# Hybrid encoder layer: windowed attention, state-space scan, memory attention and projections

A Trainium2 kernel in Tile, and a series of changes to it. Each change is traced through the code, then its result is given.

Weight rows are loaded from DRAM, split into an F32R high part `h` and a remainder `l`, and multiplied on the Tensor engine against resident activation quads `cur["H", q]` and `cur["L", q]`, with three matmuls per row and output tile into the `acc` PSUM tiles. Between weight rows `run` advances generators in two lanes: attention and memory work in lane 0, state-space work in lane 1. `tc.issue_after` keeps the instructions of each step behind the instructions named in `marks` on the same engine. Intermediate results pass through DRAM tiles such as `z_d`, `q_d` and `oT_d`. Small pools with tagged slots hold the work tiles, and semaphores generated from recorded tile accesses order the engines.

## The inputs

The reference program's inputs, by name, type and shape:

~~~text
x_prompt: float32 [1, 256, 2048]
x_sample: float32 [1, 1024, 2048]
mem_prompt: float32 [1, 256, 2048]
mem_sample: float32 [1, 256, 2048]
norm_g: float32 [1, 2048]
w_in: float32 [1, 2048, 4896]
conv_w: float32 [1, 5, 1536]
conv_b: float32 [1, 1536]
dt_bias: float32 [1, 2, 16]
a_log: float32 [1, 2, 16]
d_skip: float32 [1, 16]
ssd_norm_g: float32 [1, 1024]
q_norm_g: float32 [1, 64]
k_norm_g: float32 [1, 64]
sink: float32 [1, 8]
mem_norm_g: float32 [1, 2048]
w_mem_kv: float32 [1, 2048, 1024]
mq_norm_g: float32 [1, 128]
mk_norm_g: float32 [1, 128]
w_out: float32 [1, 2048, 2048]
~~~

## The kernel

This version passes the check below. Parts that the changes do not touch are left out, as marked.

~~~python
import math
from collections import deque
from contextlib import ExitStack
import concourse.bass as bass
import concourse.tile as tile
from concourse import mybir
from concourse.masks import make_identity
from concourse._compat import with_exitstack
F32 = mybir.dt.float32
F32R = mybir.dt.float32r
BF16 = mybir.dt.bfloat16
I32 = mybir.dt.int32
U32 = mybir.dt.uint32
AF = mybir.ActivationFunctionType
ALU = mybir.AluOpType
AX = mybir.AxisListType
P = 128
D = 2048
KT = D // P
NT = 10
NS = 8
EPS = 1e-6
HP = (30, 100, 100)
MR = ((1.9, 0), (1.9, 0))
SCR = 1024
CH, WB, RB, WA, WBB = 4, 3, 4, 5, 4
RBB = 4
RATES = ({'kv': (4.0, 1.0), 'z1': (2.2, 1.7)},
         {'kv': (1.5, 1.5), 'x': (2.1, 2.15), 'q': (2.25, 2.5), 'za': (2.15, 2.5), 'z0': (2.1, 2.5),
          'z1': (2.1, 2.55), 'mq': (2.0, 2.7), 'zm': (1.75, 2.75), 'o': (2.15, 2.4)})
FAR = 1e30
UNITS = (0, 8, 1, 9, 2, 10, 3, 11, 4, 12, 5, 13, 6, 7)
PAIRS = ('za0', 'za1', 'zm0', 'zm1', 'y0', 'y1', 'm0', 'm1', 'x0', 'x1', 'x2', 'x3', 'x4', 'x5')
C_X, C_Z, C_DT, C_Q, C_K, C_V, C_ZA, C_MQ, C_ZM = 0, 1536, 2560, 2592, 3104, 3232, 3360, 3872, 4384
R_G, R_MG, R_SG, R_CB, R_CW, R_N = 0, 16, 32, 40, 52, 112
# ... lines 36 to 42 left out
):
    nc = tc.nc
    V, A, G, T, S = nc.vector, nc.scalar, nc.gpsimd, nc.tensor, nc.sync
    x_prompt, x_sample, mem_prompt, mem_sample = x_prompt[0], x_sample[0], mem_prompt[0], mem_sample[0]
    def xrow(t):
        return x_sample[t * P:(t + 1) * P] if t < NS else x_prompt[(t - NS) * P:(t - NS + 1) * P]
    def mrow(i):
        return mem_sample[i * P:(i + 1) * P] if i < 2 else mem_prompt[(i - 2) * P:(i - 1) * P]
    cp = ctx.enter_context(tc.tile_pool(name="cp", bufs=1))
    xp = ctx.enter_context(tc.tile_pool(name="xp", bufs=1))
    wp = ctx.enter_context(tc.tile_pool(name="wp", bufs=3))
    rp = ctx.enter_context(tc.tile_pool(name="rp", bufs=2))
    ev = ctx.enter_context(tc.tile_pool(name="ev", bufs=2))
    sm = ctx.enter_context(tc.tile_pool(name="sm", bufs=2))
    early, beside = ExitStack(), ExitStack()
    fin = early.enter_context(tc.tile_pool(name="early", bufs=1))
    acc = ctx.enter_context(tc.tile_pool(name="acc", bufs=5, space=bass.MemoryType.PSUM))
    mix = ctx.enter_context(tc.tile_pool(name="mix", bufs=3, space=bass.MemoryType.PSUM))
    dr = ctx.enter_context(tc.tile_pool(name="dr", bufs=1, space=bass.MemoryType.DRAM))
    def const(shape, name, dtype=F32):
        return cp.tile(shape, dtype, tag=name, name=name)
    def lconst(shape, name, dtype=F32):
        return cl.tile(shape, dtype, tag=name, name=name)
    def psum(name):
        return mix.tile([P, 512], F32, tag="mix", name=name)
# ... lines 68 to 74 left out
    whole = rp.tile([P, 640], F32, tag="ch", name="whole", bufs=CH)[:, :P]
# ... lines 76 to 79 left out
    def dram(shape, name):
        return dr.tile(shape, F32, tag=name, name=name)
# ... lines 82 to 96 left out
    mv_d = dram([P, 4, 512], "mv_d")
    def rsqrt(dst, src, scale, n):
        G.tensor_scalar(out=dst, in0=src, scalar1=scale, scalar2=EPS, op0=ALU.mult, op1=ALU.add)
        G.tensor_tensor(out=dst, in0=dst, in1=mhalf[:, :n], op=ALU.pow)
    def hv(ap, n=8):
        return ap.rearrange("p (h d) -> p h d", h=n)
    def hb(ap, n, d):
        return ap.unsqueeze(2).broadcast_to([P, n, d])
    lanes = (deque(), deque())
    turn = [0]
    done = set()
    def queue(lane, fn, ts):
        for t in ts:
            lanes[lane].append(((fn.__name__, t), fn(t)))
    marks = []
    def step(lane):
        name, gen = lane[0]
        try:
            with ExitStack() as st:
                for ins in marks:
                    st.enter_context(tc.issue_after(ins))
                next(gen)
        except StopIteration:
            lane.popleft()
            done.add(name)
# ... lines 122 to 131 left out
    def need(fn, ts):
        for t in ts:
            while (fn.__name__, t) not in done:
                step(next(x for x in lanes if any(nm == (fn.__name__, t) for nm, _ in x)))
# ... lines 136 to 139 left out
    def new_quad(q):
        cur["H", q] = xp.tile([P, 4, 640], F32R, tag=f"xH{q}", name=f"xH{q}")
        cur["L", q] = xp.tile([P, 4, 640], F32R, tag=f"xL{q}", name=f"xL{q}")
    def fill_direct(q, j, src, gain=None, n=640, norm=False):
        ch = rp.tile([P, 640], F32, tag="ch", name="chd", bufs=CH)[:, :n]
# ... lines 145 to 149 left out
        if norm:
            V.scalar_tensor_tensor(out=ch, in0=ch, scalar=gain, in1=rbc[1], op0=ALU.mult, op1=ALU.mult)
            gain = None
        if gain is None:
# ... lines 154 to 158 left out
        yield
    def wsplit(raw, h, l):
        a = A.activation(h, raw, AF.Copy)
        b = V.tensor_sub(l, raw, h.bitcast(F32))
        marks[:] = a.ins, b.ins
    def w_laid(src, n):
        def load(k, raw):
            S.dma_start(raw, src[k])
        return load, n
    def laid_in(name):
        o, n, tok_ = W_AT[name]
        flat = w_in_laid[o:o + D * n]
        return flat.rearrange("(k p c) -> k p c", p=P, c=n if tok_ else 512)
    def w_in_rows(name):
        return w_laid(laid_in(name), W_AT[name][1])
    def w_mem_rows(c):
        return w_laid(w_mem_laid[c], 512)
    def w_out_rows(c):
        return w_laid(w_out_laid[c], 512)
    TURNED = [4 * q + m for q in (0, 2, 1, 3) for m in range(4)]
    PAIRED = [k + 8 * i for k in range(8) for i in range(2)]
    def block_tok(w, nt, evac, before_last=None, feats=range(KT), places=range(KT)):
        load, n = w
        ps = [acc.tile([P, 512], F32, tag="acc", name="acc") for _ in range(nt)]
        hls = {}
        for k in range(KT):
            raw = wp.tile([P, 512], F32, tag="wraw", name="wraw", bufs=RB)
            load(feats[k], raw[:, :n])
            with tc.high_priority(offset=HP[2]):
                h = wp.tile([P, 512], F32R, tag="wh", name="wh", bufs=WB)
                l = wp.tile([P, 512], F32R, tag="wl", name="wl", bufs=WB)
                wsplit(raw[:, :n], h[:, :n], l[:, :n])
            hls[k] = h, l
            if k == KT - 2:
                continue
            if k == KT - 1 and before_last is not None:
                before_last(k)
            for t in range(nt):
                for k_ in ((k - 1, k) if k == KT - 1 else (k,)):
                    q, m = divmod(places[k_], 4)
                    h, l = hls[k_]
                    sh = cur["H", q][:, m, t * P:(t + 1) * P]
                    sl = cur["L", q][:, m, t * P:(t + 1) * P]
                    T.matmul(ps[t][:, :n], sh, h[:, :n], start=(k_ == 0), stop=False)
                    T.matmul(ps[t][:, :n], sh, l[:, :n], start=False, stop=False)
                    T.matmul(ps[t][:, :n], sl, h[:, :n], start=False, stop=(k_ == KT - 1))
                if k == KT - 1:
                    with tc.high_priority(offset=HP[0]):
                        evac(t, ps[t])
            if k == KT - 1:
                yield k - 1
            yield k
    def block_feat(name, evac):
        ps = [[acc.tile([P, 512], F32, tag="acc", name="acc") for _ in range(2)] for _ in range(2)]
        src = laid_in(name)
        hls = {}
        for kk in range(KT // 2):
            raw = wp.tile([P, 512], F32, tag="wraw", name="wraw", bufs=RB)
            S.dma_start(raw, src[kk])
            with tc.high_priority(offset=HP[2]):
                h = wp.tile([P, 2, 256], F32R, tag="wh", name="wh", bufs=WB)
                l = wp.tile([P, 2, 256], F32R, tag="wl", name="wl", bufs=WB)
                wsplit(raw, h.rearrange("p a c -> p (a c)"), l.rearrange("p a c -> p (a c)"))
            hls[kk] = h, l
            if kk == KT // 2 - 2:
                continue
            tail = kk == KT // 2 - 1
            for kks in ([(kk - 1, kk)] if tail else [(kk,)]):
                for f in range(2):
                    for k in [2 * x + j for x in kks for j in range(2)]:
                        q, m = divmod(k, 4)
                        sh, sl = [x[:, k % 2, f * P:(f + 1) * P] for x in hls[k // 2]]
                        for half in range(2):
                            c = slice(half * 320, half * 320 + 320)
                            o = ps[f][half][:, :320]
                            T.matmul(o, sh, cur["H", q][:, m, c], start=(k == 0), stop=False)
                            T.matmul(o, sh, cur["L", q][:, m, c], start=False, stop=False)
                            T.matmul(o, sl, cur["H", q][:, m, c], start=False, stop=(k == KT - 1))
                    if tail and f == 0:
                        with tc.high_priority(offset=HP[1]):
                            evac(0, ps[0])
            for k in range(2 * kks[0], 2 * kk + 2):
                yield k
        with tc.high_priority(offset=HP[1]):
            evac(1, ps[1])
    def ev_gate(c, base):
        def f(i, ps):
            z = ev.tile([P, 512], F32, tag="evt" if i % 2 else "evu", name="zs")
            A.activation(z, ps, AF.Tanh, scale=0.5)
            V.scalar_tensor_tensor(out=z, in0=z, scalar=1.0, in1=ps, op0=ALU.add, op1=ALU.mult)
            S.dma_start(z_d[c][base + i], z)
        return f
    def ev_gateT(c, grp, f0):
        def f(fc, ps):
            z = ev.tile([P, 640], F32, tag="evu", name="zs")
            for b in range(2):
                zb, p = z[:, b * 320:b * 320 + 320], ps[b][:, :320]
                A.activation(zb, p, AF.Tanh, scale=0.5)
                V.scalar_tensor_tensor(out=zb, in0=zb, scalar=1.0, in1=p, op0=ALU.add, op1=ALU.mult)
            S.dma_start(zT_d[c][grp][:, f0 + fc, :], z)
        return f
    def ev_raw(dst, base):
        def f(i, ps):
            z = ev.tile([P, 512], F32, tag="evt" if i % 2 else "evu", name="qs")
            A.activation(z, ps, AF.Copy)
            S.dma_start(dst[base + i], z)
        return f
    def ev_dtkv(base):
        def f(i, ps):
            t = base + i
            r = ev.tile([P, P], F32, tag="evt" if i % 2 else "evu", name="kraw")
            A.activation(r, ps[:, 32:160], AF.Copy)
            S.dma_start(k_d[t], r)
            V.tensor_add(dt_all[:, t, :], ps[:, :32], dtb)
            V.tensor_copy(v_all[:, i + (2 if base else 0), :], ps[:, 160:288])
        return f
    left = deque()
    def some_left():
        with ExitStack() as st:
            for ins in marks:
                st.enter_context(tc.issue_after(ins))
            left.popleft()()
    def conv_work(grp, fc, u):
# ... lines 282 to 284 left out
        def first_tap():
            c.append(ev.tile([P, 650], F32, tag="evt", name="c")[:, :n])
            A.activation(c[0], u[:, :n], AF.Identity, scale=cw[0], bias=vec[:, R_CB + fc:R_CB + fc + 1])
        def tap(k):
            if grp == 0 and k == 2:
                V.tensor_copy(carry[:, fc, :], u[:, 638:642])
            V.scalar_tensor_tensor(out=c[0], in0=u[:, k:k + n], scalar=cw[k], in1=c[0], op0=ALU.mult, op1=ALU.add)
        def silu():
            A.activation(u[:, :n], c[0], AF.Tanh)
        def last():
            V.scalar_tensor_tensor(out=u[:, :n], in0=u[:, :n], scalar=1.0, in1=c[0], op0=ALU.add, op1=ALU.mult)
            if grp == 0:
                S.dma_start(xbc_d[fc, :, 0:638], u[:, :638])
            else:
                S.dma_start(xbc_d[fc, :, 638:1024], u[:, :386])
                S.dma_start(xbc_d[fc, :, 1024:1280], u[:, 390:646])
        return [first_tap] + [lambda k=k: tap(k) for k in range(1, 5)] + [silu, last]
    def conv_two(a, b):
        def both(f, g):
            def h():
                f()
                g()
            return h
        return a[:4] + [both(a[4], b[0]), both(a[5], b[1]), a[6]] + b[2:]
    def ev_conv(grp, f0):
        us = []
        def f(fc, ps):
            fc = f0 + fc
            u = ev.tile([P, 650], F32, tag="evu", name="u")
# ... lines 314 to 323 left out
    def ev_out(c0):
        def f(t, ps):
            if t in (0, 3):
                yt = rp.tile([P, 640], F32, tag="ch", name="yt", bufs=CH)[:, :512]
            else:
                yt = ev.tile([P, 512], F32, tag="evt" if t == 2 else "evu", name="yt")
# ... lines 330 to 333 left out
    def w2(name):
        return mp.tile([P, 512], F32, tag="wa", name=name, bufs=WA)
    def ev_mk(i, ps):
        kr = ev.tile([P, 512], F32, tag="evt" if i % 2 else "evu", name="mkr")
        A.activation(kr, ps, AF.Copy)
        S.dma_start(mr_d[i], kr)
    def ev_mv(i, ps):
        o = ev.tile([P, 512], F32, tag="evt" if i % 2 else "evu", name="mvo")
        A.activation(o, ps, AF.Copy)
        S.dma_start(mv_d[:, i, :], o)
    def mk_prep(i):
# ... lines 345 to 348 left out
        ss = sm.tile([P, 4], F32, tag="s4", name="ss", bufs=4)
# ... lines 350 to 353 left out
        r = sm.tile([P, 4], F32, tag="s4", name="r", bufs=4)
# ... lines 355 to 374 left out
    def mem_values(b):
        S.dma_start(mv, mv_d[:, 2 * b:2 * b + 2, :])
        yield
        yield
        for a in range(2):
            V.tensor_scalar(out=mv[:, a, :], in0=mv[:, a, :], scalar1=rx[:, 10 + 2 * b + a:11 + 2 * b + a],
                            scalar2=None, op0=ALU.mult)
        yield
# ... lines 383 to 391 left out
    def k_fetch(t):
        r = w2("kr")[:, :P]
        S.dma_start(r, k_d[t])
        return r
    def q_fetch(t):
        q = w2("q")
        S.dma_start(q, q_d[t])
        return q
    def mq_fetch(t):
        qr = mp.tile([P, 512], F32R, tag="wa", name="mq", bufs=WA)
        if t < 5:
            S.dma_start(hv(qr.bitcast(F32), 4), mT_d[:, :, t * P:(t + 1) * P])
        else:
            S.dma_start(qr.bitcast(F32), mq_d[t])
        return qr
    fetch = {"k_prep": k_fetch, "attn": q_fetch, "mem_attn": mq_fetch}
    def taken(name, t):
        return fetched.pop((name, t)) if (name, t) in fetched else fetch[name](t)
    def fetch_next():
        name = lanes[0][1][0] if len(lanes[0]) > 1 else ("", 0)
        if name[0] in fetch:
            fetched[name] = fetch[name[0]](name[1])
    def k_prep(t):
        r = taken("k_prep", t)
        yield
        ss = sm.tile([P, 2], F32, tag="s2", name="kss", bufs=4)
# ... lines 418 to 420 left out
        rr = sm.tile([P, 2], F32, tag="s2", name="krr", bufs=4)
# ... lines 422 to 426 left out
        kh = mp.tile([P, 4, 2, 64], F32R, tag="wa", name="kh", bufs=WA)
# ... lines 428 to 443 left out
    def kv_shift():
        V.tensor_copy(kT[:, :, 0:2 * P], kT[:, :, 3 * P:5 * P].bitcast(F32))
        V.tensor_copy(kL[:, :, 0:2 * P], kL[:, :, 3 * P:5 * P].bitcast(F32))
        V.tensor_copy(v_all[:, 0:2, :], v_all[:, 3:5, :])
    def dt_prep(t0):
# ... lines 449 to 455 left out
        e, s = [mp.tile([P, 512], F32, tag="xs", name=n, bufs=2)[:, :160] for n in "es"]
        w, l = [mp.tile([P, 512], F32, tag="ya", name=n, bufs=2)[:, :160] for n in "wl"]
# ... lines 458 to 504 left out
        ps = psum("pact")
        T.transpose(ps[:, :P], ac[:, 0:128], ident)
        T.transpose(ps[:32, P:2 * P], ac[:, 128:160], ident)
        acT = wb("acT", shape=(P, 512))
        A.activation(acT[:, :P], ps[:, :P], AF.Copy)
        A.activation(acT[:32, P:2 * P], ps[:32, P:2 * P], AF.Copy)
# ... lines 511 to 513 left out
    def slot(i, name, shape, dtype=F32):
        return mp.tile([P] + shape, dtype, tag=f"lg{i}", name=name, bufs=1)
    WRITTEN = mybir.DependencyInfo(mybir.DependencyClass.Sync, mybir.DependencyReason.DATA)
    def turn_words(out, words, wrote):
        i = T.transpose(out.bitcast(F32R), words, identr)
        for w in wrote:
            tc.add_manual_dep(i.ins, w.ins.name, WRITTEN, reason="the words' writer")
    def as_words(i, name, shape):
        w = slot(i, name, shape, F32R)
        G.memset(w.bitcast(F32)[(slice(None),) + tuple(slice(n - 1, n) for n in shape)], 0.0)
        return w
    def attn(t):
        lo, hi = (0, NS) if t < NS else (NS, NT)
        k0, k1 = max(lo, t - 1), min(hi, t + 2)
        na = k1 - k0
        nk = na * P
        d0 = (k0 - (t - 1)) * P
        s0 = k0 if t < 4 else k0 - 3
        grp, ti = divmod(t, 5)
        tc_ = slice(ti * P, (ti + 1) * P)
        q = taken("attn", t)
        yield
        sq = w2("sq")
        A.activation(sq, q, AF.Square)
        ss = sm.tile([P, 8], F32, tag="s8", name="qss", bufs=4)
        V.reduce_sum(out=ss, in_=hv(sq), axis=AX.X)
        r = sm.tile([P, 8], F32, tag="s8", name="qr", bufs=4)
# ... lines 541 to 548 left out
        for b in range(2):
            qh = mp.tile([P, 4, 2, 64], F32R, tag="wa", name="qh", bufs=WA)
# ... lines 551 to 556 left out
            for a in range(4):
                T.transpose(ps[:, a * P:(a + 1) * P].bitcast(F32R), qf[:, a * P:(a + 1) * P], identr)
            o = mp.tile([P, 512], F32R, tag="qT", name="qT", bufs=2)
            A.activation(o, ps, AF.Copy)
            qT.append(o)
        z = w2("za")
        S.dma_start(hv(z, 4), zT_d[0][grp][:, :, tc_])
        yield
        ns8 = nsink.rearrange("p (v r) -> p r v", v=2)
        state_ = {}
        def scores(rr):
            lg = slot(rr, "lg", [2, 385])
            G.tensor_copy(lg[:, :, nk:nk + 1], ns8[:, rr, :].unsqueeze(2))
            nm = sm.tile([P, 2], F32, tag="m2", name="nm", bufs=10)
            for kv in range(2):
                h = 4 * kv + rr
                ps = psum("psc")
                st = qT[kv][:, rr * P:(rr + 1) * P]
                T.matmul(ps[:, :nk], st, kT[:, kv, s0 * P:s0 * P + nk], start=True, stop=False)
                T.matmul(ps[:, :nk], st, kL[:, kv, s0 * P:s0 * P + nk], start=False, stop=True)
                V.tensor_tensor_reduce(out=lg[:, kv, :nk], in0=pdist[:, d0:d0 + nk], in1=ps[:, :nk], scale=2.0 ** -(h + 1),
                                       scalar=nsink[:, h:h + 1], op0=ALU.add, op1=ALU.min, accum_out=nm[:, kv:kv + 1])
            den = sm.tile([P, 2], F32, tag="m2", name="den", bufs=10)
            for kv in range(2):
                A.activation(lg[:, kv, :nk + 1], lg[:, kv, :nk + 1], AF.Exp, scale=-1.0, bias=nm[:, kv:kv + 1],
                             accum_out=den[:, kv:kv + 1])
            V.reciprocal(out=den, in_=den)
            wrote = [V.tensor_scalar(out=lg[:, kv, :nk], in0=lg[:, kv, :nk], scalar1=den[:, kv:kv + 1], scalar2=0.5,
                                     op0=ALU.mult, op1=ALU.mult) for kv in range(2)]
            state_[rr] = wrote
        def turn_(rr):
            wrote = state_.pop(rr)
            lg = as_words(rr, "lgw", [2, 385])
            pts = []
            for kv in range(2):
                pt = psum("ppt")
                pts.append(pt)
                for a in range(na):
                    turn_words(pt[:, a * P:(a + 1) * P], lg[:, kv, a * P:(a + 1) * P], wrote[kv:kv + 1])
            pT = state_["pT", rr] = slot(rr, "pT", [2, 385])
            for kv in range(2):
                A.activation(pT[:, kv, :nk], pts[kv][:, :nk], AF.Copy)
        oT = w2("oT")
        def values():
            po = psum("po")
            for rr in range(4):
                pT = state_.pop(("pT", rr))
                for a in range(na):
                    for kv in range(2):
                        T.matmul(po[kv * 64:kv * 64 + 64, rr * P:(rr + 1) * P], v_all[:, s0 + a, kv * 64:kv * 64 + 64],
                                 pT[:, kv, a * P:(a + 1) * P], start=(a == 0), stop=(a == na - 1))
            V.tensor_mul(oT, po, z)
# ... lines 609 to 621 left out
        yield
# ... lines 623 to 628 left out
        values()
        yield
        S.dma_start(oT_d[0][grp][:, :, tc_], hv(oT, 4))
    def mem_attn(t):
        grp, ti = divmod(t, 5)
        tc_ = slice(ti * P, (ti + 1) * P)
        qr = taken("mem_attn", t)
        q = qr.bitcast(F32)
        yield
        def turned():
            ps = psum("pmq")
            for h in range(4):
                T.transpose(ps[:, h * P:(h + 1) * P].bitcast(F32R), qr[:, h * P:(h + 1) * P], identr)
            return ps
        tok_ = turned() if grp == 0 else q
        sq = w2("sq")
        A.activation(sq, tok_, AF.Square)
        ss = sm.tile([P, 4], F32, tag="s4", name="mss", bufs=4)
        V.reduce_sum(out=ss, in_=hv(sq, 4), axis=AX.X)
        r = sm.tile([P, 4], F32, tag="s4", name="mr", bufs=4)
# ... lines 649 to 651 left out
        qh = mp.tile([P, 512], F32R, tag="qT", name="mqh", bufs=2)
        A.activation(qh, feat_, AF.Copy)
        ql = mp.tile([P, 512], F32R, tag="qT", name="mql", bufs=2)
# ... lines 655 to 658 left out
        yield
        st_ = {}
        def scores(hp):
            ps = psum("pms")
            for j in range(2):
                h = 2 * hp + j
                c = slice(h * P, (h + 1) * P)
                o = ps[:, j * 256:(j + 1) * 256]
                T.matmul(o, qh[:, c], mkH[:, h, :], start=True, stop=False)
                T.matmul(o, qh[:, c], mkL[:, h, :], start=False, stop=False)
                T.matmul(o, ql[:, c], mkH[:, h, :], start=False, stop=True)
            m = sm.tile([P, 2], F32, tag="m2", name="mm", bufs=10)
            V.reduce_max(out=m, in_=hv(ps, 2), axis=AX.X)
            V.scalar_tensor_tensor(out=m, in0=m, scalar=-1.0, in1=r[:, 2 * hp:2 * hp + 2], op0=ALU.mult, op1=ALU.mult)
            pr = slot(hp, "mpr", [512])
            den = sm.tile([P, 2], F32, tag="m2", name="mden", bufs=10)
            for j in range(2):
                A.activation(pr[:, j * 256:(j + 1) * 256], ps[:, j * 256:(j + 1) * 256], AF.Exp,
                             scale=r[:, 2 * hp + j:2 * hp + j + 1], bias=m[:, j:j + 1], accum_out=den[:, j:j + 1])
            V.reciprocal(out=den, in_=den)
            wrote = []
            for j in range(2):
                c = slice(j * 256, (j + 1) * 256)
                wrote.append(V.tensor_scalar(out=pr[:, c], in0=pr[:, c], scalar1=den[:, j:j + 1], scalar2=0.5,
                                             op0=ALU.mult, op1=ALU.mult))
            st_[hp] = wrote
        def turn_(hp):
            wrote = st_[hp]
            pr = as_words(hp, "mprw", [513])
            pt = psum("pmt")
            for a in range(4):
                turn_words(pt[:, a * P:(a + 1) * P], pr[:, a * P:(a + 1) * P], wrote[a // 2:a // 2 + 1])
            pT = slot(hp, "mpT", [512])
            A.activation(pT, pt, AF.Copy)
            st_[hp] = pT
        oT = w2("moT")
        def values(hp):
            pT = st_.pop(hp)
            po = psum("pmo")
            for j in range(2):
                h = 2 * hp + j
                for a in range(2):
                    T.matmul(po[:, j * P:(j + 1) * P], mv[:, a, h * P:(h + 1) * P],
                             pT[:, (2 * j + a) * P:(2 * j + a + 1) * P], start=(a == 0), stop=(a == 1))
            c = slice(hp * 256, (hp + 1) * 256)
            V.tensor_mul(oT[:, c], po[:, :256], z[:, c])
        scores(0)
        yield
# ... lines 707 to 720 left out
    def wb(name, dtype=F32, shape=(P, 512)):
        return mp.tile(list(shape), dtype, tag="wb", name=name, bufs=WBB)
    def ssd_up(t):
# ... lines 724 to 726 left out
        bcr = mp.tile([P, 4, P], F32R, tag="bc", name="bc", bufs=1)
# ... lines 728 to 740 left out
        bth = mp.tile([P, 2, P], F32R, tag="btok", name="bth", bufs=1)
        btl = mp.tile([P, 2, P], F32R, tag="btl", name="btl", bufs=1)
        V.tensor_copy(bth, hv(ps[:, 256:512], 2))
        V.tensor_sub(btl, hv(ps[:, 256:512], 2), bth.bitcast(F32))
        cb = mp.tile([P, 2, P], F32, tag="cb", name="cb", bufs=1)
# ... lines 746 to 751 left out
        cbd = sm.tile([P, 2], F32, tag="s2", name="cbd", bufs=4)
        V.reduce_sum(out=cbd, in_=cd2, axis=AX.X)
        dco = sm.tile([P, 16], F32, tag="dco", name="dco", bufs=2)
# ... lines 755 to 760 left out
        def rows(q):
            rf = mp.tile([P, 512], F32, tag="rf", name="rf", bufs=2)
            mt = mp.tile([P, 512], F32, tag="rb", name="rb", bufs=RBB)
# ... lines 764 to 769 left out
        for g in range(2):
# ... lines 771 to 773 left out
            xt = mp.tile([P, 512], F32, tag="xs", name="xs", bufs=2)
# ... lines 775 to 777 left out
        def into(ps, g, h, l):
            T.matmul(ps, bth[:, g, :], h, start=True, stop=False)
            T.matmul(ps, bth[:, g, :], l, start=False, stop=False)
            T.matmul(ps, btl[:, g, :], h, start=False, stop=True)
        ya = []
        for g in range(2):
            c = slice(g * 512, (g + 1) * 512)
            a = mp.tile([P, 512], F32, tag="ya", name="ya", bufs=2)
# ... lines 786 to 827 left out
        def expo(q):
            for d, r in enumerate(rows_[q]):
                for j in range(4):
                    c = slice(j * P, (j + 1) * P)
                    h = 16 * d + 4 * q + j
                    A.activation(r[:, c], r[:, c], AF.Identity, bias=wj_all[:, (t + 1) % 6, h:h + 1])
        def choose(q):
            rf, mt = rows_[q]
            V.copy_predicated(hv(mt, 4), upper.bitcast(U32).unsqueeze(1).broadcast_to([P, 4, P]), hv(rf, 4))
            A.activation(mt, mt, AF.Exp)
        def weights(q):
            mt = rows_.pop(q)[1]
            V.tensor_mul(hv(mt, 4), hv(mt, 4), cb[:, q // 2, :].unsqueeze(1).broadcast_to([P, 4, P]))
            mts[q] = mt
# ... lines 842 to 851 left out
        def skip(g):
            sk = wb("sk") if not first else ya[g]
            V.tensor_mul(hv(sk), hv(xsT[g]), hb(dco[:, 8 * g:8 * g + 8], 8, 64))
            if not first:
                V.tensor_add(ya[g], ya[g], sk)
            S.dma_start(yp_d[t][:, g * 512:(g + 1) * 512], ya[g])
# ... lines 858 to 894 left out
    def norm_ssd():
        if "y" in last_y:
            t, ys, rs = last_y.pop("y")
            for g in range(2):
                V.tensor_scalar(out=ys[g], in0=ys[g], scalar1=rs[:, g:g + 1], scalar2=None, op0=ALU.mult)
                last_y[g] = t, ys[g]
    def turn_ssd(g):
        if g in last_y:
# ... lines 903 to 906 left out
            o = mp.tile([P, 512], F32, tag="rb", name="so", bufs=RBB)
            A.activation(o, ps, AF.Copy)
            S.dma_start(oT_d[2 + g][t // 5][:, :, t % 5 * P:(t % 5 + 1) * P], hv(o, 4))
    def ssd_down(t):
# ... lines 911 to 913 left out
        ss = sm.tile([P, 2], F32, tag="s2", name="yss", bufs=4)
        if not last:
            cc = mp.tile([P, 2, P], F32, tag="btok", name="cc", bufs=1)
            S.dma_start(cc, xbc_d[10:12, :, tok].rearrange("f p c -> p f c"))
        ld = []
        for g in range(2):
            c = slice(g * 512, (g + 1) * 512)
            y = mp.tile([P, 512], F32, tag="ya" if t % 2 else "rf", name="yd", bufs=2)
            S.dma_start(y, yp_d[t][:, c])
            if g == 0 and t < 5:
                z = mp.tile([P, 512], F32R, tag="xs", name="zd", bufs=2)
                S.dma_start(hv(z.bitcast(F32), 4), yT_d[:, :, tok])
            else:
                z = mp.tile([P, 512], F32, tag="xs", name="zd", bufs=2)
# ... lines 928 to 932 left out
            d = mp.tile([P, 4, P], F32R, tag="rb", name="ydT", bufs=RBB)
            S.dma_start(d.bitcast(F32), yd_d[t][:, 4 * g:4 * g + 4, :])
            ld.append((y, z, st, d))
        def diag_in(g):
            ps = psum("pd")
            for j in range(4):
                T.transpose(ps[:, j * P:(j + 1) * P].bitcast(F32R), ld[g][3][:, j, :], identr)
            V.tensor_add(ld[g][0], ld[g][0], ps)
# ... lines 941 to 970 left out
        rs = sm.tile([P, 2], F32, tag="s2", name="yrs", bufs=4)
# ... lines 972 to 986 left out
    def seven_load(k):
        q, j = divmod(k, 4)
        raw[k] = [rp.tile([P, 640], F32, tag="ch", name=n, bufs=CH) for n in ("ra", "rb_")]
        S.dma_start(raw[k][0], oT_d[q][1][:, j, :])
        S.dma_start(raw[k][1], oT_d[2 + q][1][:, j, :])
    def seven_sums(k):
# ... lines 993 to 995 left out
        t, u = sums[k] = [fin.tile([P, 2, 320], F32, tag="tt", name="tt", bufs=4) for _ in range(2)]
        for o, x, y in ((t[:, 0], a[:, 1], a[:, 0]), (u[:, 0], b[:, 1], a[:, 1]), (t[:, 1], b[:, 1], t[:, 0]),
                        (u[:, 1], b[:, 0], t[:, 1])):
            V.tensor_sub(o, x, y)
    def in_two(k, c, src):
        h, l = [x[:, c] for x in rows[k]]
        A.activation(h, src, AF.Copy)
        V.tensor_sub(l, src, h.bitcast(F32))
    def seven_rows(k):
        if k < 4:
            rows[k] = [fin.tile([P, 7, 320], F32R, tag=f"{n}{k}", name=n, bufs=1) for n in ("rH", "rL")]
        else:
            rows[k] = [xp.tile([P, 8, 320], F32R, tag=f"x{n}{k - 4}", name=f"r{n}") for n in "HL"]
# ... lines 1009 to 1011 left out
    def seven_split(k, i):
        in_two(k, slice(1 + 2 * i, 3 + 2 * i), sums[k][i])
# ... lines 1014 to 1020 left out
    def beside_step(j):
        with ExitStack() as st:
            for ins in marks:
                st.enter_context(tc.issue_after(ins))
            for f, *args in sorted(plan.get(j, ()), key=lambda x: (x[0] is seven_load, x[1])):
                f(*args)
    def ev_pair(u):
        r0, r1 = [ev.tile([P, 2, 320], F32, tag=n, name="yr") for n in ("evt", "evu")]
        w = rp.tile([P, 2, 320], F32, tag="ch", name="yu", bufs=CH)
# ... lines 1030 to 1032 left out
        def add(out, ps, x):
            V.tensor_tensor(out=out, in0=ps, in1=x, op=ALU.add)
# ... lines 1035 to 1057 left out
    def weight_sums(src, i):
        if i >= 8 * src.shape[0]:
            return
        if i == 0 and src is w_in_pairs:
            raw = fin.tile([P, 512], F32, tag="xst", name="wraw0")
        elif i == 1 and src is w_in_pairs:
            raw = ev.tile([P, 512], F32, tag="evt", name="wraw1")
        else:
            raw = wp.tile([P, 512], F32, tag="wraw", name="wraw", bufs=RB)
        S.dma_start(raw, src[i // 8, i % 8])
        with tc.high_priority(offset=HP[2]):
            sums = fin.tile([P, 384], F32, tag="ws", name="ws", bufs=3)
# ... lines 1070 to 1075 left out
    def block_pair(src, u, rows_of, begin, lead=1):
        ps = {p: (acc.tile([P, 512], F32, tag="acc", name="acc") if i < 5 else psum("accm"))[:, :320]
              for i, p in enumerate(seven)}
        parts, last_split = {}, list(marks)
        for k in range(8):
            weight_sums(src, 8 * u + k + lead)
            with tc.high_priority(offset=HP[2]):
                raw, sums = ahead.pop(0)
                h = [wp.tile([P, 512], F32R, tag="wh", name="wh", bufs=WB),
                     fin.tile([P, 384], F32R, tag="sh", name="sh", bufs=3)]
                l = [wp.tile([P, 512], F32R, tag="wl", name="wl", bufs=WB),
                     fin.tile([P, 384], F32R, tag="sl", name="sl", bufs=3)]
# ... lines 1088 to 1110 left out
    def rows_out(k, p, c):
        return [x[:, c] for x in rows[k]]
    tt = {}
    def rows_in(k, p, c):
        if c in (1, 2, 3, 4):
            return [x[:, {1: 0, 3: 1, 4: 2, 2: 3}[c]] for x in tt[k]]
        q, m = divmod(k if p == 1 else k + 8, 4)
        return [cur[n, q][:, m, 320 * (p == 3):320 * (p == 3) + 320] for n in "HL"]
    def p_load(k):
        raw[k] = [rp.tile([P, 640], F32, tag="ch", name=n, bufs=CH) for n in ("ra", "rb_")]
        for i in range(2):
            r = k + 8 * i
            S.dma_start(raw[k][i], x_turned[0, r * P:(r + 1) * P, :])
# ... lines 1124 to 1133 left out
    def p_sums(k):
        a, b = [hv(x, 2) for x in raw[k]]
        for o, x, y in ((a[:, 0], a[:, 1], a[:, 0]), (a[:, 1], b[:, 1], a[:, 1]), (b[:, 1], b[:, 1], a[:, 0]),
                        (b[:, 0], b[:, 0], b[:, 1])):
            V.tensor_sub(o, x, y)
    def p_split(k):
        tt[k] = h, l = [fin.tile([P, 4, 320], F32R, tag=f"{n}{k}", name=n) for n in ("tH", "tL")]
        for i, x in enumerate(raw.pop(k)):
            c = slice(2 * i, 2 * i + 2)
            A.activation(h[:, c], hv(x, 2), AF.Copy)
            V.tensor_sub(l[:, c], hv(x, 2), h[:, c].bitcast(F32))
# ... lines 1145 to 1160 left out
    def ev_seven(kind, f0):
        work, o = (conv_left, 2) if kind is None else (turned_left if kind is mT_d else gate_left, 0)
        def begin(u):
            if kind is None:
                tiles = [rp.tile([P, 650], F32, tag="ch", name="u", bufs=CH) for _ in range(2)]
                for x in tiles:
                    V.memset(x[:, :2], 0.0)
            else:
                tiles = [ev.tile([P, 650], F32, tag="evu", name="r") for _ in range(2)]
            r0, r1 = [hv(x[:, o:o + 640], 2) for x in tiles]
            w = None
            def f(p, ps):
                nonlocal w
                if p == 1:
                    w = fin.tile([P, 2, 320], F32, tag="xst", name="yu")
# ... lines 1176 to 1191 left out
    def conv_left(_, f0, us):
        return conv_two(*[conv_work(0, f0 + i, us[i]) for i in range(2)])
    def turned_left(dst, f0, rs):
        def store():
            for i in range(2):
                S.dma_start(dst[:, f0 + i, :], rs[i][:, :640])
        return [store]
    def gate_left(dst, f0, rs):
        th = []
        def tanhs():
            for r in rs:
                th.append(ev.tile([P, 640], F32, tag="evt", name="th"))
                A.activation(th[-1], r[:, :640], AF.Tanh, scale=0.5)
        def last(i):
            V.scalar_tensor_tensor(out=th[i], in0=th[i], scalar=1.0, in1=rs[i][:, :640], op0=ALU.add, op1=ALU.mult)
            S.dma_start(dst[:, f0 + i, :], th[i])
        return [tanhs, lambda: last(0), lambda: last(1)]
    def stats(tiles, place, ahead=4, group=None):
# ... lines 1210 to 1212 left out
        for g in range(0, n, group):
            m = min(group, n - g)
            for i in range(m + ahead):
                if i >= ahead:
                    t, c = divmod(g + i - ahead, 4)
                    if c == 0:
                        s4 = sm.tile([P, 4], F32, tag="s4", name="xs4", bufs=4)
# ... lines 1220 to 1231 left out
    def x_stats(_):
        yield from stats([(xrow(t), t) for t in range(5)],
                         lambda i: fin.tile([P, 512], F32, tag=f"t{'HL'[i % 2]}{7 - i // 2 % 6}", name="xst"), ahead=8)
    def stage_stats():
        yield from stats([(mrow(i), 10 + i) for i in range(4)] + [(xrow(t), t) for t in range(5, 10)],
                         lambda i: fin.tile([P, 512], F32, tag="xst", name="sst"), ahead=1, group=3)
    def run(gen, rates, after=None, hold=0, lag=2, extra=None):
        for k in gen:
            if after is not None:
                pend.extend(after(k))
            if hold:
                for _ in range(2 if k < KT - 4 else 0):
                    if pend:
                        u = pend.popleft()()
                        next(u)
                        next(u)
            else:
                if loaded and (len(loaded) == lag or not pend or k >= KT - 4):
                    next(loaded.popleft())
                if pend and k < KT - 4:
                    loaded.append(pend.popleft()())
                    next(loaded[-1])
            if k >= hold:
                pump(rates)
            if extra is not None:
                extra(k)
    def part(fn, *a, **kw):
        return lambda: fn(*a, **kw)
    def x_rows(grp):
        yield
        yield
        rbc[grp] = fin.tile([P, 640], F32, tag="rbc", name="rbc") if grp == 0 else \
            slot(3, "rbc", [640])
        for o, n in ((0, 4), (4, 1)):
            ps = psum("prx")
            for i in range(n):
                t = 5 * grp + o + i
                T.matmul(ps[:, i * P:(i + 1) * P], rx[:, t:t + 1].broadcast_to([P, P]), ident, start=True, stop=True)
            V.tensor_copy(rbc[grp][:, o * P:(o + n) * P], ps[:, :n * P])
        yield
    def refill_x(grp):
        def f(k):
            q, last = divmod(k, 4)
            if last != 3:
                return []
            need(x_rows, [grp])
            return [part(fill_direct, q, j, x_turned[grp, (4 * q + j) * P:(4 * q + j + 1) * P, :],
                         gain=vec[:, R_G + 4 * q + j:R_G + 4 * q + j + 1], norm=True) for j in range(4)]
        return f
    def refill_o(grp, when):
# ... lines 1282 to 1290 left out
    def refill_mem(q):
        return [part(fill_direct, (0, 2, 1, 3)[q], j, mem_turned[(4 * q + j) * P:(4 * q + j + 1) * P, :],
                     gain=vec[:, R_MG + 4 * q + j:R_MG + 4 * q + j + 1], n=512) for j in range(4)]
    def distances(_):
        disti = mp.tile([P, 512], I32, tag="wa", name="disti", bufs=WA)[:, :384]
# ... lines 1296 to 1329 left out
    warm = sm.tile([P, 1], F32, tag="warm", name="warm", bufs=1)
    A.activation(warm, one, AF.Exp)
    zero = ev.tile([P, 256], F32, tag="evt", name="zero")
    V.memset(zero, 0.0)
    for _ in range(5):
        T.matmul(psum("warm")[:, :256], zero[:, :P], zero, start=True, stop=True)
    first = refill_mem(0)
    for _ in first[0]():
        pass
    w_mk = w_mem_rows(0)
    pend.extend(first[1:] + [u for q in range(1, 4) for u in refill_mem(q)])
    queue(0, x_stats, [0])
    queue(0, x_rows, [0])
    run(block_tok(w_mk, 4, ev_mk, places=TURNED), MR[0], hold=8)
    V.tensor_scalar(out=vec[:, R_CB:], in0=vec[:, R_CB:], scalar1=0.5, scalar2=None, op0=ALU.mult)
    run(block_tok(w_mem_rows(1), 4, ev_mv, places=TURNED), MR[1], extra=p_step)
    def tok(name, w, evac, after=None, grp=0):
        run(block_tok(w, 5, evac), RATES[grp][name], after)
    def feat(name, b, evac, grp, after=None, extra=None):
        run(block_feat(f"{name}{b}", evac), [r / 2 for r in RATES[grp][name]], after, lag=3, extra=extra)
    run(block_tok(w_in_rows("q"), 5, ev_raw(q_d, 0), feats=PAIRED, places=PAIRED), (0, 0),
        extra=lambda k: p_step(16 + k))
    dests = (zT_d[0][0], zT_d[1][0], yT_d, mT_d)
    units = [(dests[i // 2], i % 2 * 2) if i < 8 else (None, 2 * (i - 8)) for i in UNITS]
    squares = stage_stats()
    owe = 0.0
    for u, unit in enumerate(units):
        for k in block_pair(w_in_pairs, u, rows_in, ev_seven(*unit), lead=2):
            if k in (0, 2, 4, 5):
                next(squares, None)
            owe = owe + (1.4 if k < 7 else 0.0) if left else 0.0
            while owe >= 1:
                owe -= 1
# ... lines 1363 to 1367 left out
    cl = beside.enter_context(tc.tile_pool(name="cl", bufs=1))
    mp = beside.enter_context(tc.tile_pool(name="mp", bufs=2))
# ... lines 1370 to 1398 left out
    queue(1, dt_prep, [0])
    def when_done(n, then):
        told = []
        def f(k):
            for _ in range(n):
                if left:
                    some_left()
            if not left and not told:
                told.append(then())
        return f
    queue(0, mem_attn, range(5))
    run(block_tok(w_in_rows("z1"), 5, ev_gate(1, 0)), RATES[0]["z1"], refill_x(1),
        extra=when_done(1, lambda: queue(1, ssd_up, range(4))))
    def one_left(k):
        if left:
            some_left()
    for b in range(6):
        feat("x", b, ev_conv(1, 2 * b), 1, extra=one_left)
    def gate(name, c, after=None):
        for b in range(2):
            feat(name, b, ev_gateT(c, 1, 2 * b), 1, after if b else None)
    need(attn, range(4))
    kv_shift()
    run(block_tok(w_kv, 5, ev_dtkv(5)), RATES[1]["kv"], extra=lambda k: some_left() if left else None)
    queue(0, k_prep, range(5, 10))
    queue(0, attn, [4])
    queue(1, dt_prep, [5])
    run(block_tok(w_in_rows("q"), 5, ev_raw(q_d, 5)), RATES[1]["q"], extra=when_done(2, lambda: queue(1, ssd_up, range(4, 8))))
    gate("za", 0)
    queue(0, attn, range(5, 10))
    tok("z0", w_in_rows("z0"), ev_gate(0, 5), grp=1)
    tok("z1", w_in_rows("z1"), ev_gate(1, 5), grp=1)
    queue(1, ssd_down, range(7, -1, -1))
    queue(1, ssd_up, range(8, 10))
    queue(1, ssd_down, range(9, 7, -1))
    tok("mq", w_in_rows("mq"), ev_raw(mq_d, 5), grp=1)
    gate("zm", 1, refill_o(0, {3: 0, 7: 1}))
    queue(0, mem_attn, range(5, 8))
    queue(0, mem_swap, [0])
    queue(0, mem_values, [1])
    queue(0, mem_attn, range(8, 10))
    for c in range(2):
        tok("o", w_out_rows(c), ev_out(c * 512), None if c else refill_o(0, {1: 2, 5: 3}), grp=1)
    for c in range(2, 4):
        j0 = 16 * (c - 3)
        for k in block_tok(w_out_rows(c), 5, ev_out(c * 512), before_last=lambda _: beside_step(j0 + 14)):
            if j0 + k == -7:
# ... lines 1446 to 1449 left out
                fin = ctx.enter_context(tc.tile_pool(name="fin", bufs=2))
# ... lines 1451 to 1473 left out
_INS = ['x_prompt', 'x_sample', 'mem_prompt', 'mem_sample', 'dt_bias', 'a_log', 'd_skip', 'q_norm_g', 'k_norm_g',
        'sink', 'mq_norm_g', 'mk_norm_g', 'x_turned', 'mem_turned', 'w_in_laid', 'w_in_pairs', 'w_mem_laid', 'w_out_laid',
        'w_out_pairs', 'vecs']
_OUTS = [((640, 2048), 'float32'), ((2048, 640), 'float32')]
def kernel(**inputs):
# ... lines 1479 to 1504 left out
    for name in _INS:
        a = _np.ascontiguousarray(inputs[name])
        arrays[f"in_{name}_dram"] = a
        args.append(nc.dram_tensor(f"in_{name}_dram", a.shape, _mybir.dt.from_np(a.dtype), kind="ExternalInput").ap())
    for i, (shape, dtype) in enumerate(_OUTS):
        dt = _mybir.dt.from_np(_np.dtype(dtype))
        args.append(nc.dram_tensor(f"out_{i}_dram", shape, dt, kind="ExternalOutput").ap())
# ... lines 1512 to 1517 left out
~~~

## The check

Each version is built for the chip and then run in the instruction-level simulator with its race detector on. The run must end, and the outputs must be finite and agree with the reference within bounds. A version can fail by a data race (a PSUM bank conflict among them), a semaphore race, a deadlock, NaN or inf, wrong values, a read of memory that it has not written, or a refusal by the build. The simulator fills memory that was never written with NaN and refuses most reads of bytes that still belong to an earlier tile. Tile gives a tile its slot at its first write; tiles of one tag take their slots in the order in which the code first writes them, while other ready work may be reordered; a deadlock over slots is found when the kernel is built.

## Change 1, to the kernel above

~~~diff
--- before.py
+++ after.py
@@ -511,17 +511,6 @@
         S.dma_start(ac_d[grp][0:P, :], acT[:, :P])
         S.dma_start(ac_d[grp][P:160, :], acT[:32, P:2 * P])
         yield
-    def slot(i, name, shape, dtype=F32):
-        return mp.tile([P] + shape, dtype, tag=f"lg{i}", name=name, bufs=1)
-    WRITTEN = mybir.DependencyInfo(mybir.DependencyClass.Sync, mybir.DependencyReason.DATA)
-    def turn_words(out, words, wrote):
-        i = T.transpose(out.bitcast(F32R), words, identr)
-        for w in wrote:
-            tc.add_manual_dep(i.ins, w.ins.name, WRITTEN, reason="the words' writer")
-    def as_words(i, name, shape):
-        w = slot(i, name, shape, F32R)
-        G.memset(w.bitcast(F32)[(slice(None),) + tuple(slice(n - 1, n) for n in shape)], 0.0)
-        return w
     def attn(t):
         lo, hi = (0, NS) if t < NS else (NS, NT)
         k0, k1 = max(lo, t - 1), min(hi, t + 2)
@@ -565,7 +554,7 @@
         ns8 = nsink.rearrange("p (v r) -> p r v", v=2)
         state_ = {}
         def scores(rr):
-            lg = slot(rr, "lg", [2, 385])
+            lg = mp.tile([P, 2, 385], F32, tag="lg", name="lg", bufs=2)
             G.tensor_copy(lg[:, :, nk:nk + 1], ns8[:, rr, :].unsqueeze(2))
             nm = sm.tile([P, 2], F32, tag="m2", name="nm", bufs=10)
             for kv in range(2):
@@ -581,31 +570,30 @@
                 A.activation(lg[:, kv, :nk + 1], lg[:, kv, :nk + 1], AF.Exp, scale=-1.0, bias=nm[:, kv:kv + 1],
                              accum_out=den[:, kv:kv + 1])
             V.reciprocal(out=den, in_=den)
-            wrote = [V.tensor_scalar(out=lg[:, kv, :nk], in0=lg[:, kv, :nk], scalar1=den[:, kv:kv + 1], scalar2=0.5,
-                                     op0=ALU.mult, op1=ALU.mult) for kv in range(2)]
-            state_[rr] = wrote
+            for kv in range(2):
+                V.tensor_scalar(out=lg[:, kv, :nk], in0=lg[:, kv, :nk], scalar1=den[:, kv:kv + 1], scalar2=0.5,
+                                op0=ALU.mult, op1=ALU.mult)
+            state_[rr] = lg
         def turn_(rr):
-            wrote = state_.pop(rr)
-            lg = as_words(rr, "lgw", [2, 385])
-            pts = []
+            lg = state_.pop(rr)
+            if rr % 2 == 0:
+                state_["pT"] = mp.tile([P, 2, 2, 384], F32, tag="pT", name="pT", bufs=1)
+            pT = state_["pT"]
             for kv in range(2):
                 pt = psum("ppt")
-                pts.append(pt)
                 for a in range(na):
-                    turn_words(pt[:, a * P:(a + 1) * P], lg[:, kv, a * P:(a + 1) * P], wrote[kv:kv + 1])
-            pT = state_["pT", rr] = slot(rr, "pT", [2, 385])
-            for kv in range(2):
-                A.activation(pT[:, kv, :nk], pts[kv][:, :nk], AF.Copy)
+                    T.transpose(pt[:, a * P:(a + 1) * P], lg[:, kv, a * P:(a + 1) * P], ident)
+                A.activation(pT[:, kv, rr % 2, :nk], pt[:, :nk], AF.Copy)
         oT = w2("oT")
-        def values():
+        def values(half):
+            pT = state_.pop("pT")
             po = psum("po")
-            for rr in range(4):
-                pT = state_.pop(("pT", rr))
-                for a in range(na):
-                    for kv in range(2):
-                        T.matmul(po[kv * 64:kv * 64 + 64, rr * P:(rr + 1) * P], v_all[:, s0 + a, kv * 64:kv * 64 + 64],
-                                 pT[:, kv, a * P:(a + 1) * P], start=(a == 0), stop=(a == na - 1))
-            V.tensor_mul(oT, po, z)
+            for a in range(na):
+                for kv in range(2):
+                    T.matmul(hv(po[kv * 64:kv * 64 + 64, :2 * P], 2), v_all[:, s0 + a, kv * 64:kv * 64 + 64],
+                             pT[:, kv, :, a * P:(a + 1) * P], start=(a == 0), stop=(a == na - 1))
+            c = slice(half * 2 * P, (half + 1) * 2 * P)
+            V.tensor_mul(oT[:, c], po[:, :2 * P], z[:, c])
         scores(0)
         yield
         scores(1)
@@ -619,6 +607,7 @@
         yield
         scores(3)
         yield
+        values(0)
         yield
         turn_(2)
         yield
@@ -626,7 +615,7 @@
         yield
         fetch_next()
         yield
-        values()
+        values(1)
         yield
         S.dma_start(oT_d[0][grp][:, :, tc_], hv(oT, 4))
     def mem_attn(t):
@@ -670,25 +659,25 @@
             m = sm.tile([P, 2], F32, tag="m2", name="mm", bufs=10)
             V.reduce_max(out=m, in_=hv(ps, 2), axis=AX.X)
             V.scalar_tensor_tensor(out=m, in0=m, scalar=-1.0, in1=r[:, 2 * hp:2 * hp + 2], op0=ALU.mult, op1=ALU.mult)
-            pr = slot(hp, "mpr", [512])
+            pr = mp.tile([P, 512], F32, tag="lg", name="mpr", bufs=2)
             den = sm.tile([P, 2], F32, tag="m2", name="mden", bufs=10)
             for j in range(2):
                 A.activation(pr[:, j * 256:(j + 1) * 256], ps[:, j * 256:(j + 1) * 256], AF.Exp,
                              scale=r[:, 2 * hp + j:2 * hp + j + 1], bias=m[:, j:j + 1], accum_out=den[:, j:j + 1])
             V.reciprocal(out=den, in_=den)
-            wrote = []
             for j in range(2):
                 c = slice(j * 256, (j + 1) * 256)
-                wrote.append(V.tensor_scalar(out=pr[:, c], in0=pr[:, c], scalar1=den[:, j:j + 1], scalar2=0.5,
-                                             op0=ALU.mult, op1=ALU.mult))
-            st_[hp] = wrote
+                V.tensor_scalar(out=pr[:, c], in0=pr[:, c], scalar1=den[:, j:j + 1], scalar2=0.5,
+                                op0=ALU.mult, op1=ALU.mult)
+            st_[hp] = pr
         def turn_(hp):
-            wrote = st_[hp]
-            pr = as_words(hp, "mprw", [513])
+            pr = st_[hp]
             pt = psum("pmt")
             for a in range(4):
-                turn_words(pt[:, a * P:(a + 1) * P], pr[:, a * P:(a + 1) * P], wrote[a // 2:a // 2 + 1])
-            pT = slot(hp, "mpT", [512])
+                T.transpose(pt[:, a * P:(a + 1) * P], pr[:, a * P:(a + 1) * P], ident)
+            if hp == 0:
+                st_["pT"] = mp.tile([P, 2, 768], F32, tag="pT", name="mpT", bufs=1)
+            pT = st_["pT"][:, hp, :512]
             A.activation(pT, pt, AF.Copy)
             st_[hp] = pT
         oT = w2("moT")
@@ -1261,7 +1250,7 @@
         yield
         yield
         rbc[grp] = fin.tile([P, 640], F32, tag="rbc", name="rbc") if grp == 0 else \
-            slot(3, "rbc", [640])
+            mp.tile([P, 640], F32, tag="lg", name="rbc", bufs=2)
         for o, n in ((0, 4), (4, 1)):
             ps = psum("prx")
             for i in range(n):
~~~

Scores move from four `lg{i}` slots to a two-buffer `lg` tag, are transposed as plain F32 tiles into a one-buffer `pT`, and `values` runs once per half. Two things are to be checked: whether every reader of one `pT` is issued before the next `pT` is first written, and whether the `lg` order of `rbc`, `lg` and `mpr` lets each tile be released before its slot is needed.

`turn_` makes a `pT` when `rr % 2 == 0`, so one `attn` call makes two, and the tag has one slot. The readers are the matmuls of `values(half)`, which takes the handle with `state_.pop("pT")`. `values(0)` stands between `scores(3)` and `turn_(2)`, the call that makes the second tile. `values(1)` stands before the store that ends the call, and `step` advances only `lane[0]`, so a later call of lane 0 starts after it. These matmuls need no later `pT`. `mem_attn` makes one `pT` per call, when `hp == 0`, and its `values(hp)` reads the part of `hp`. The halves write columns 0:256 and 256:512 of `oT`, so the store reads written bytes.

`lg` has two slots. An `lg` or `mpr` tile is last read by its own transposes, whose PSUM tiles are emptied into `pT`; none needs a later tile of the tag. `rbc` is read by the `V.scalar_tensor_tensor` of `fill_direct`, which works on a `ch` tile and takes no `lg` slot. A tile that waits for a slot therefore waits for work that does not need it. Two slots of 770 words and 1536 words of `pT` make 3076 words, against 3080 for the four earlier slots.

Verdict: it passes the check.

Result: the version passed the check.

## Change 2, on top of change 1

~~~diff
--- before.py
+++ after.py
@@ -511,6 +511,15 @@
         S.dma_start(ac_d[grp][0:P, :], acT[:, :P])
         S.dma_start(ac_d[grp][P:160, :], acT[:32, P:2 * P])
         yield
+    place = [0]
+    def score_tile(name, shape):
+        place[0] ^= 1
+        tag = f"lg{place[0]}"
+        return tag, mp.tile([P] + shape, F32, tag=tag, name=name, bufs=1)
+    def as_words(tag, name, shape):
+        w = mp.tile([P] + shape, F32R, tag=tag, name=name, bufs=1)
+        G.memset(w.bitcast(F32)[(slice(None),) + tuple(slice(n - 1, n) for n in shape)], 0.0)
+        return w
     def attn(t):
         lo, hi = (0, NS) if t < NS else (NS, NT)
         k0, k1 = max(lo, t - 1), min(hi, t + 2)
@@ -554,7 +563,7 @@
         ns8 = nsink.rearrange("p (v r) -> p r v", v=2)
         state_ = {}
         def scores(rr):
-            lg = mp.tile([P, 2, 385], F32, tag="lg", name="lg", bufs=2)
+            tag, lg = score_tile("lg", [2, 385])
             G.tensor_copy(lg[:, :, nk:nk + 1], ns8[:, rr, :].unsqueeze(2))
             nm = sm.tile([P, 2], F32, tag="m2", name="nm", bufs=10)
             for kv in range(2):
@@ -573,16 +582,16 @@
             for kv in range(2):
                 V.tensor_scalar(out=lg[:, kv, :nk], in0=lg[:, kv, :nk], scalar1=den[:, kv:kv + 1], scalar2=0.5,
                                 op0=ALU.mult, op1=ALU.mult)
-            state_[rr] = lg
+            state_[rr] = tag
         def turn_(rr):
-            lg = state_.pop(rr)
+            lg = as_words(state_.pop(rr), "lgw", [2, 385])
             if rr % 2 == 0:
                 state_["pT"] = mp.tile([P, 2, 2, 384], F32, tag="pT", name="pT", bufs=1)
             pT = state_["pT"]
             for kv in range(2):
                 pt = psum("ppt")
                 for a in range(na):
-                    T.transpose(pt[:, a * P:(a + 1) * P], lg[:, kv, a * P:(a + 1) * P], ident)
+                    T.transpose(pt[:, a * P:(a + 1) * P].bitcast(F32R), lg[:, kv, a * P:(a + 1) * P], identr)
                 A.activation(pT[:, kv, rr % 2, :nk], pt[:, :nk], AF.Copy)
         oT = w2("oT")
         def values(half):
@@ -659,7 +668,7 @@
             m = sm.tile([P, 2], F32, tag="m2", name="mm", bufs=10)
             V.reduce_max(out=m, in_=hv(ps, 2), axis=AX.X)
             V.scalar_tensor_tensor(out=m, in0=m, scalar=-1.0, in1=r[:, 2 * hp:2 * hp + 2], op0=ALU.mult, op1=ALU.mult)
-            pr = mp.tile([P, 512], F32, tag="lg", name="mpr", bufs=2)
+            tag, pr = score_tile("mpr", [512])
             den = sm.tile([P, 2], F32, tag="m2", name="mden", bufs=10)
             for j in range(2):
                 A.activation(pr[:, j * 256:(j + 1) * 256], ps[:, j * 256:(j + 1) * 256], AF.Exp,
@@ -669,12 +678,12 @@
                 c = slice(j * 256, (j + 1) * 256)
                 V.tensor_scalar(out=pr[:, c], in0=pr[:, c], scalar1=den[:, j:j + 1], scalar2=0.5,
                                 op0=ALU.mult, op1=ALU.mult)
-            st_[hp] = pr
+            st_[hp] = tag
         def turn_(hp):
-            pr = st_[hp]
+            pr = as_words(st_[hp], "mprw", [513])
             pt = psum("pmt")
             for a in range(4):
-                T.transpose(pt[:, a * P:(a + 1) * P], pr[:, a * P:(a + 1) * P], ident)
+                T.transpose(pt[:, a * P:(a + 1) * P].bitcast(F32R), pr[:, a * P:(a + 1) * P], identr)
             if hp == 0:
                 st_["pT"] = mp.tile([P, 2, 768], F32, tag="pT", name="mpT", bufs=1)
             pT = st_["pT"][:, hp, :512]
@@ -1250,7 +1259,7 @@
         yield
         yield
         rbc[grp] = fin.tile([P, 640], F32, tag="rbc", name="rbc") if grp == 0 else \
-            mp.tile([P, 640], F32, tag="lg", name="rbc", bufs=2)
+            mp.tile([P, 640], F32, tag="lg0", name="rbc", bufs=1)
         for o, n in ((0, 4), (4, 1)):
             ps = psum("prx")
             for i in range(n):
~~~

Score tiles alternate between the tags `lg0` and `lg1`, and `turn_` transposes them through an F32R tile that `as_words` opens on the same slot with a one-element memset. Two things are to be checked: whether each transpose is ordered after the `V.tensor_scalar` that wrote its words, and whether the tag kept for a `turn_` still holds that call's scores when `as_words` takes the slot.

The scaled words are written by `V.tensor_scalar` through the tile `lg`. `as_words` then opens `lgw`, a different tile, on the same one-slot tag and writes one element, [1, 384]. That `G.memset` waits for the release of `lg`, so Pool comes after the scaling. The transposes read columns 0 to 383 at most of each half; they never touch the zeroed element, so they gain no dependency on the memset. The scaling is recorded under `lg`, so it gives the reads of `lgw` none either.

The Trainium skill, on the page "Trainium Architecture — The Big Picture", states that engines synchronise only through semaphores. No printed line makes the transpose for kv = 0, a = 0 wait for the kv = 0 `V.tensor_scalar`; the Tensor engine may read those bytes while they are being scaled, on a chip too.

The tag itself serves in the printed calls: `scores(3)` uses the other tag from the one `turn_(2)` takes. `mem_attn` leaves the same gap for `mprw`, but `need(attn, range(4))` finds no `attn` queued after `queue(0, mem_attn, range(5))`, so lane 0 reaches `attn` first.

Verdict: it fails with a data race.

Result: the version failed with a data race.

~~~text
RaceCondition: Single-core race (core 0)
READ(lgw_8505) without proper synchronization with prior op WRITE(lg_8389) which is DVE instruction #889, but this READ is only synchronized with DVE instructions through #887.
Prior Instruction I-8404 : DVE TensorScalarPtr wait:S[DVE_49]>=878 out=[dt.float32@lg_8389_set:[[770, 128], [1, 384]]] in=[dt.float32@lg_8389_set:[[770, 128], [1, 384]], dt.float32@den_8400_set:[[2, 128], [1, 1]], 0.5] op0=AluOpType.mult reverse0=False op1=AluOpType.mult reverse1=False apply_transpose=False is_tensor_scalar_addr=False is_scalar_tensor_tensor=False is_tensor_tensor_scan=False negate_second_output=False 
[cut]
~~~

## Change 3, on top of change 1

~~~diff
--- before.py
+++ after.py
@@ -511,6 +511,20 @@
         S.dma_start(ac_d[grp][0:P, :], acT[:, :P])
         S.dma_start(ac_d[grp][P:160, :], acT[:32, P:2 * P])
         yield
+    place = [0]
+    def score_tile(name, shape):
+        place[0] ^= 1
+        tag = f"lg{place[0]}"
+        return tag, mp.tile([P] + shape, F32, tag=tag, name=name, bufs=1)
+    WRITTEN = mybir.DependencyInfo(mybir.DependencyClass.Sync, mybir.DependencyReason.DATA)
+    def turn_words(out, words, wrote):
+        i = T.transpose(out.bitcast(F32R), words, identr)
+        for w in wrote:
+            tc.add_manual_dep(i.ins, w.ins.name, WRITTEN, reason="the words' writer")
+    def as_words(tag, name, shape):
+        w = mp.tile([P] + shape, F32R, tag=tag, name=name, bufs=1)
+        G.memset(w.bitcast(F32)[(slice(None),) + tuple(slice(n - 1, n) for n in shape)], 0.0)
+        return w
     def attn(t):
         lo, hi = (0, NS) if t < NS else (NS, NT)
         k0, k1 = max(lo, t - 1), min(hi, t + 2)
@@ -554,7 +568,7 @@
         ns8 = nsink.rearrange("p (v r) -> p r v", v=2)
         state_ = {}
         def scores(rr):
-            lg = mp.tile([P, 2, 385], F32, tag="lg", name="lg", bufs=2)
+            tag, lg = score_tile("lg", [2, 385])
             G.tensor_copy(lg[:, :, nk:nk + 1], ns8[:, rr, :].unsqueeze(2))
             nm = sm.tile([P, 2], F32, tag="m2", name="nm", bufs=10)
             for kv in range(2):
@@ -570,19 +584,19 @@
                 A.activation(lg[:, kv, :nk + 1], lg[:, kv, :nk + 1], AF.Exp, scale=-1.0, bias=nm[:, kv:kv + 1],
                              accum_out=den[:, kv:kv + 1])
             V.reciprocal(out=den, in_=den)
-            for kv in range(2):
-                V.tensor_scalar(out=lg[:, kv, :nk], in0=lg[:, kv, :nk], scalar1=den[:, kv:kv + 1], scalar2=0.5,
-                                op0=ALU.mult, op1=ALU.mult)
-            state_[rr] = lg
+            wrote = [V.tensor_scalar(out=lg[:, kv, :nk], in0=lg[:, kv, :nk], scalar1=den[:, kv:kv + 1], scalar2=0.5,
+                                     op0=ALU.mult, op1=ALU.mult) for kv in range(2)]
+            state_[rr] = tag, wrote
         def turn_(rr):
-            lg = state_.pop(rr)
+            tag, wrote = state_.pop(rr)
+            lg = as_words(tag, "lgw", [2, 385])
             if rr % 2 == 0:
                 state_["pT"] = mp.tile([P, 2, 2, 384], F32, tag="pT", name="pT", bufs=1)
             pT = state_["pT"]
             for kv in range(2):
                 pt = psum("ppt")
                 for a in range(na):
-                    T.transpose(pt[:, a * P:(a + 1) * P], lg[:, kv, a * P:(a + 1) * P], ident)
+                    turn_words(pt[:, a * P:(a + 1) * P], lg[:, kv, a * P:(a + 1) * P], wrote[kv:kv + 1])
                 A.activation(pT[:, kv, rr % 2, :nk], pt[:, :nk], AF.Copy)
         oT = w2("oT")
         def values(half):
@@ -659,7 +673,7 @@
             m = sm.tile([P, 2], F32, tag="m2", name="mm", bufs=10)
             V.reduce_max(out=m, in_=hv(ps, 2), axis=AX.X)
             V.scalar_tensor_tensor(out=m, in0=m, scalar=-1.0, in1=r[:, 2 * hp:2 * hp + 2], op0=ALU.mult, op1=ALU.mult)
-            pr = mp.tile([P, 512], F32, tag="lg", name="mpr", bufs=2)
+            tag, pr = score_tile("mpr", [512])
             den = sm.tile([P, 2], F32, tag="m2", name="mden", bufs=10)
             for j in range(2):
                 A.activation(pr[:, j * 256:(j + 1) * 256], ps[:, j * 256:(j + 1) * 256], AF.Exp,
@@ -669,12 +683,12 @@
                 c = slice(j * 256, (j + 1) * 256)
                 V.tensor_scalar(out=pr[:, c], in0=pr[:, c], scalar1=den[:, j:j + 1], scalar2=0.5,
                                 op0=ALU.mult, op1=ALU.mult)
-            st_[hp] = pr
+            st_[hp] = tag
         def turn_(hp):
-            pr = st_[hp]
+            pr = as_words(st_[hp], "mprw", [512])
             pt = psum("pmt")
             for a in range(4):
-                T.transpose(pt[:, a * P:(a + 1) * P], pr[:, a * P:(a + 1) * P], ident)
+                T.transpose(pt[:, a * P:(a + 1) * P].bitcast(F32R), pr[:, a * P:(a + 1) * P], identr)
             if hp == 0:
                 st_["pT"] = mp.tile([P, 2, 768], F32, tag="pT", name="mpT", bufs=1)
             pT = st_["pT"][:, hp, :512]
@@ -1250,7 +1264,7 @@
         yield
         yield
         rbc[grp] = fin.tile([P, 640], F32, tag="rbc", name="rbc") if grp == 0 else \
-            mp.tile([P, 640], F32, tag="lg", name="rbc", bufs=2)
+            mp.tile([P, 640], F32, tag="lg0", name="rbc", bufs=1)
         for o, n in ((0, 4), (4, 1)):
             ps = psum("prx")
             for i in range(n):
~~~

Score tiles alternate between `lg0` and `lg1` and are transposed as F32R words, with manual dependencies in `attn` and a `[512]` tile `mprw` in `mem_attn`. Two things are to be checked: whether the element that `as_words` zeroes lies outside the columns the transposes read, and whether each transpose in both `turn_` functions is ordered after the `V.tensor_scalar` that wrote its words.

In `attn`, `as_words` gets `[2, 385]` and zeroes element [1, 384], while the transposes stop at column 383. In `mem_attn` it gets `[512]` and zeroes element 511. The transpose with a = 3 reads columns 384:512, so it takes a zero in place of the last probability of the pair's second head, which is a wrong value.

In `attn`, `turn_words` adds a Sync edge from each transpose to `wrote[kv:kv + 1]`. In `mem_attn`, `st_[hp] = tag` keeps no instruction, and `turn_` calls a plain `T.transpose`. The scaling is recorded under `mpr` and the read under `mprw`, two tiles on one slot. The memset waits for the release of `mpr`, but only a = 3 overlaps element 511 and is ordered behind it. The transpose with a = 0 reads columns 0:128, which the j = 0 `V.tensor_scalar` wrote as part of 0:256, and no wait orders that read behind that write.

That unordered read is met before the zero matters, because a = 0 is issued before a = 3 and outputs are compared only after the run. A chip could likewise read unscaled words.

Verdict: it fails with a data race.

Result: the version failed with a data race.

~~~text
RaceCondition: Single-core race (core 0)
READ(mprw_10317) without proper synchronization with prior op WRITE(mpr_10191) which is DVE instruction #1134, but this READ is only synchronized with DVE instructions through #1132.
Prior Instruction I-10196 : DVE TensorScalarPtr wait:S[DVE_49]>=1099 out=[dt.float32@mpr_10191_set:[[512, 128], [1, 256]]] in=[dt.float32@mpr_10191_set:[[512, 128], [1, 256]], dt.float32@mden_10192_set:[[2, 128], [1, 1]], 0.5] op0=AluOpType.mult reverse0=False op1=AluOpType.mult reverse1=False apply_transpose=False is_tensor_scalar_addr=False is_scalar_tensor_tensor=False is_tensor_tensor_scan=False negate_second_output=False 
[cut]
~~~
